# A change to a kernel

A Trainium2 kernel in Tile for eight cores. Each change is traced through the code before it is run; then its result is given, and at the end why.

## The inputs

From the reference program:

~~~python
D_MODEL = 1024
BATCH = 1
SEQ = 256
DEPTH = 1
MEM_LEN = 256
DA_HEADS = 4
DA_QK_DIM = 64
DA_V_DIM = 2 * DA_QK_DIM
DA_QK_WIDTH = DA_HEADS * 2 * DA_QK_DIM
DA_WIDTH = DA_HEADS * DA_V_DIM
Q_BLOCK = 128
HG_HEADS = 4
HG_K = 128
HG_V = 128
HG_WIDTH = HG_HEADS * HG_K
HG_CHUNK = 64
CA_HEADS = 4
CA_DIM = 128
CA_WIDTH = CA_HEADS * CA_DIM
N_BRANCH = 3
IN_WIDTHS = (DA_QK_WIDTH, DA_QK_WIDTH, DA_WIDTH,
             HG_WIDTH, HG_WIDTH, HG_HEADS * HG_V, HG_HEADS * HG_V,
             CA_WIDTH, N_BRANCH * D_MODEL)
IN_TOTAL = sum(IN_WIDTHS)
N_EXPERTS = 16
N_GROUPS = 4
EXPERTS_PER_GROUP = N_EXPERTS // N_GROUPS
TOP_K = 2
D_EXPERT = 512
EPS = 1e-6
kernel_name = "hybrid_diffattn_hgrn2_memxattn_groupmoe"
_drawn_inputs = setup_float32
def setup_float32(seed: int = 0) -> dict:
    key = jax.random.key(0)
    ks = jax.random.split(key, 20)
    f32 = jnp.float32
    D = D_MODEL
    n = lambda k, shape, s: jax.random.normal(k, shape, f32) * s
    return {
        "x": n(ks[0], (BATCH, SEQ, D), 1.0),
        "mem": n(ks[1], (BATCH, MEM_LEN, D), 1.0),
        "g_mix": 1.0 + n(ks[2], (DEPTH, D), 0.02),
        "w_in": n(ks[3], (DEPTH, D, IN_TOTAL), D ** -0.5),
        "da_lambda": n(ks[4], (DEPTH, 4, DA_QK_DIM), 0.1),
        "da_sub_g": 1.0 + n(ks[5], (DEPTH, DA_V_DIM), 0.02),
        "hg_lower_bounds": n(ks[6], (DEPTH, HG_WIDTH), 0.1),
        "hg_out_g": 1.0 + n(ks[7], (DEPTH, HG_V), 0.02),
        "g_mem": 1.0 + n(ks[8], (DEPTH, D), 0.02),
        "w_mem_kv": n(ks[9], (DEPTH, D, 2 * CA_WIDTH), D ** -0.5),
        "w_branch": n(ks[10], (DEPTH, N_BRANCH, DA_WIDTH, D), DA_WIDTH ** -0.5),
        "w_out": n(ks[11], (DEPTH, D, D), 0.5 * D ** -0.5),
        "g_ffn": 1.0 + n(ks[12], (DEPTH, D), 0.02),
        "w_router": n(ks[13], (D, N_EXPERTS), D ** -0.5),
        "router_bias": n(ks[14], (N_EXPERTS,), 0.01),
        "w_exp_gate": n(ks[15], (DEPTH, N_EXPERTS, D, D_EXPERT), D ** -0.5),
        "w_exp_up": n(ks[16], (DEPTH, N_EXPERTS, D, D_EXPERT), D ** -0.5),
        "w_exp_down": n(ks[17], (DEPTH, N_EXPERTS, D_EXPERT, D), 0.5 * D_EXPERT ** -0.5),
        "g_final": 1.0 + n(ks[18], (D,), 0.02),
    }
def setup_float32(seed=0):
    import zlib
    import numpy as np
    out = dict(_drawn_inputs(seed))
    spreads = {}
    factors = {'da_lambda': 58.724,
     'hg_out_g': 20.341,
     'g_mem': 8.0,
     'g_final': 8.447,
     'da_sub_g': 5.471,
     'g_ffn': 3.359}
    for name, (base, spread) in spreads.items():
        noise = np.random.default_rng([zlib.crc32(name.encode()), seed]).standard_normal(out[name].shape)
        drawn = base * np.exp(spread * noise) if base else spread * noise
        out[name] = __import__('jax').numpy.asarray(drawn.astype(out[name].dtype))
    for name, factor in factors.items():
        out[name] = (out[name] * factor).astype(out[name].dtype)
    return out
def setup_inputs():
    return {k: jnp.asarray(v).astype(jnp.bfloat16) for k, v in setup_float32(0).items()}
~~~

## The kernel

This version passes the check below. Parts that the changes do not touch are left out, as marked.

~~~python
import numpy as np
import ml_dtypes
from contextlib import ExitStack
from concourse import mybir
import concourse.bass as bass
from concourse.masks import make_identity
BF = mybir.dt.bfloat16
F32 = mybir.dt.float32
U32 = mybir.dt.uint32
ALU = mybir.AluOpType
ACT = mybir.ActivationFunctionType
AX = mybir.AxisListType
GROUPS = [list(range(8))]
EPS = 1e-6
NEG = -1e30
BIG = 1e30
ALL = ("core_a", "core_b", "hbm")
CAP = 64
OFF = 1024
def input_shard_spec():
    return {
        "w_branch": (None, None, None, ALL),
        "w_out": (None, ALL, None),
        "w_exp_gate": (None, ALL, None, None),
        "w_exp_up": (None, ALL, None, None),
        "w_exp_down": (None, ALL, None, None),
    }
SHARE = {"xsrc": "shl8", "w_d0": "hhl8", "w_d1": "shl8", "zs": "xt", "dS": "st", "hs": "st", "gt": "hho8", "ysel": "hE", "xs0": "hK", "h2T": "hkk", "aT": "hlf", "x3": "hvv", "PT": "hD", "mgH": "q0"}
# ... lines 29 to 65 left out
def kernel(tc, ins, outs):
# ... lines 67 to 69 left out
    NS = shared_np.shape[1]
# ... lines 71 to 76 left out
    with ExitStack() as ctx:
# ... lines 78 to 80 left out
        pt = ctx.enter_context(tc.psum_pool(name="pt", bufs=2))
        pm = ctx.enter_context(tc.psum_pool(name="pm", bufs=3))
        pa = ctx.enter_context(tc.psum_pool(name="pa", bufs=3))
        def sb(shape, dt, name):
            return ap.tile(shape, dt, name=name, tag=SHARE.get(name, name))
# ... lines 86 to 92 left out
        gcol = cp.tile([128, 2, 8], BF, name="gcol")
        nc.scalar.dma_start(out=gcol[:, 0, :], in_=ins["g_mix"][0].rearrange("(k p) -> p k", p=128))
        ld(out=xt[:, 1], in_=x[128:256, :])
        cs = cp.tile([128, NS], F32, name="cs")
        def wload(dst, src, off):
            return ld(out=dst, in_=src[:, :, bass.ds(off, 128)])
        def wtile(src, off, name):
            t = wp.tile([128, 8, 128], BF, name=name)
            if src is not None:
                wload(t[:], src, off)
            return t
# ... lines 104 to 109 left out
        BR = (1, 0, 2)
        w_gt = []
        st = sb([128, 2, 1024], BF, "st")
# ... lines 113 to 121 left out
        pc = cp.tile([128, 6], F32, name="pc")
        ld(out=pc[:], in_=percore_d[bass.ds(pid, 1)].rearrange("o p f -> p (o f)"))
        bias = cp.tile([128, 2, 256], BF, name="bias")
        ld(out=bias[:], in_=bias_d[bass.ds(pid, 1)].rearrange("o p j f -> p (o j) f"))
        ld(out=cs[:, 256:896], in_=shared_d[:, 256:896])
        lamt = cp.tile([128, 4, 64], BF, name="lamt")
        ld(out=lamt[:], in_=ins["da_lambda"][0:1].to_broadcast([128, 4, 64]))
        gd = cp.tile([128, 2], BF, name="gd")
# ... lines 130 to 132 left out
        w_br = wp.tile([128, 12, 128], BF, name="w_br")
        ld(out=w_br[:], in_=ins["w_branch"][0].rearrange("b (h p) n -> p (b h) n", p=128))
        w_o = wp.tile([128, 1024], BF, name="w_o")
        ld(out=w_o[:], in_=ins["w_out"][0])
        ld(out=cs[:, 896:], in_=shared_d[:, 896:])
        g8 = cp.tile([8, 128], BF, name="g8")
        ld(out=g8[:], in_=ins["g_ffn"][0].rearrange("(q f) -> q f", q=8))
        g4 = cp.tile([4, 256], BF, name="g4")
        ld(out=g4[:], in_=ins["g_final"][:].rearrange("(q f) -> q f", q=4))
        w_rt = wp.tile([128, 8, 16], BF, name="w_rt")
        ld(out=w_rt[:], in_=ins["w_router"].rearrange("(k p) e -> p k e", p=128))
        rb = cp.tile([32, 16], BF, name="rb")
        ld(out=rb[:], in_=ins["router_bias"][:].unsqueeze(0).to_broadcast([32, 16]))
        w_g = wp.tile([128, 2, 8, 512], BF, name="w_g")
        w_u = wp.tile([128, 2, 8, 512], BF, name="w_u")
        w_d = []
        chunks = []
        def after(i, j):
            tc.add_manual_dep(i.ins, j.ins.name, mybir.DependencyInfo(mybir.DependencyClass.Sync, mybir.DependencyReason.DATA), reason="pace")
        def wchunk(dst, src, dep=None):
            i = ld(out=dst, in_=src)
            if len(chunks) >= 2:
                after(i, chunks[-2])
            if dep is not None:
                after(i, dep)
            chunks.append(i)
        wsrc = []
        for e in range(2):
            for (wt, nm) in ((w_g, "w_exp_gate"), (w_u, "w_exp_up")):
                v = ins[nm][0, e].rearrange("(k p) n -> p k n", p=128)
                for q in range(2):
                    wsrc.append((wt[:, e, q * 4:q * 4 + 4], v[:, q * 4:q * 4 + 4]))
        def load_next(n, dep=None):
            for _ in range(n):
                if len(chunks) < 8:
                    wchunk(*wsrc[len(chunks)], dep)
                else:
                    e, q = (len(chunks) - 8) // 2, len(chunks) % 2
                    v = ins["w_exp_down"][0, e].rearrange("(k p) n -> p k n", p=128)
                    if q == 0:
                        w_d.append(sb([128, 4, 1024], BF, f"w_d{e}"))
                    wchunk(w_d[e][:, q * 2:q * 2 + 2], v[:, q * 2:q * 2 + 2], dep)
        load_next(4)
        o = 0
        def take(n):
            nonlocal o
            o += n
            return cs[:, o - n:o]
        ident = take(128)
# ... lines 182 to 190 left out
        permI = take(128)
        iota = take(CAP)
        halfc = pc[:, 0:1]
        yall = [sb([128, 8, 2, 128], BF, n) for n in ("yallH", "yallA0", "yallA1")]
        xrcv = sb([128, 2, 8, 128], F32, "xrcv")
        hall = sb([128, 2, 8, 128], BF, "hall")
        call = sb([128, 2, 16], F32, "call")
        zr = sb([128, 8, 256], BF, "zr")
        oall = [sb([128, 4, 256], BF, f"oall{t}") for t in range(2)]
        shared = [t[:] for t in yall] + [xrcv[:], hall[:], call[:], zr[:]] + [t[:] for t in oall]
        cc = ctx.enter_context(tc.collective(replica_groups=GROUPS, shared_outs=shared, sems=14))
        sems = list(cc.sems)
        def bcast8(dst, src, **pat):
            rs = sems.pop(0)
            inc = cc.remote_dma_broadcast_einops(dst, src, remote_sem=rs, **pat)
            return lambda: cc.wait_inc(rs, inc, acquire=[dst])
        ctx.enter_context(tc.manual_schedule(engines={mybir.EngineType.PE, mybir.EngineType.DVE, mybir.EngineType.Activation, mybir.EngineType.Pool}))
        V, G, A, T = nc.vector, nc.gpsimd, nc.scalar, nc.tensor
        wz = cp.tile([128, 512], BF, name="wz")
        V.memset(wz[:], 0.0)
        identb = cp.tile([128, 128], BF, name="identb")
        make_identity(nc, identb[:])
        mhalf = cp.tile([128, 1], F32, name="mhalf")
        G.memset(mhalf[:], -0.5)
        AT = sb([128, 6, 128], F32, "hAT")
        G.memset(AT[:, 4], 0.0)
        def warm(n):
            psw = pt.tile([128, 512], F32, name="psw", tag="pt")
            for i in range(n):
                T.matmul(psw[:], lhsT=wz[:, 0:128], rhs=wz[:], start=True, stop=True)
        def rsq_ts(dst, ss, n, mul=1.0):
            V.tensor_scalar(out=dst, in0=ss, scalar1=mul / n, scalar2=mul * EPS, op0=ALU.mult, op1=ALU.add)
        def rsq_pow(dst):
            G.tensor_tensor(out=dst, in0=dst, in1=mhalf[0:dst.shape[0]].to_broadcast(list(dst.shape)), op=ALU.pow)
        def gscale(out_, in_, s):
            G.tensor_scalar(out=out_, in0=in_, scalar1=s, scalar2=0.0, op0=ALU.mult, op1=ALU.add)
        def square(src, ss, scale=1.0):
            junk = ap.tile([128, 1024], BF, name="junk", tag="junk", bufs=2)
            n = src.shape[1]
            A.activation(junk[:, 0:n], src, ACT.Square, accum_out=ss, scale=scale)
        class Split:
            def __init__(self, src, hi, lo, g, name):
                self.src, self.hi, self.lo, self.g, self.name = src, hi, lo, g, name
                self.ps, self.prod = {}, []
            def tr(self, j, c):
                self.ps[j, c] = (pa if c else pt).tile([128, 4, 128], BF, name="ps_t", tag="pa" if c else "pt")
                for k in range(c * 4, c * 4 + 4):
                    T.transpose(self.ps[j, c][:, k - c * 4], self.src[:, j, k * 128:(k + 1) * 128], identb[:])
            def mul(self, j, c):
                sl = slice(c * 4, c * 4 + 4)
                if c == 0:
                    self.prod.append(ap.tile([128, 8, 128], F32, name="prod_" + self.name, tag="prod", bufs=2))
                V.tensor_tensor(out=self.prod[j][:, sl], in0=self.ps[j, c][:], in1=self.g[:, sl].unsqueeze(2).to_broadcast([128, 4, 128]), op=ALU.mult)
            def high(self, j, c):
                sl = slice(c * 4, c * 4 + 4)
                A.copy(self.hi[:, sl, j], self.prod[j][:, sl])
            def low(self, j, c, eng):
                sl = slice(c * 4, c * 4 + 4)
                eng.tensor_tensor(out=self.lo[:, sl, j], in0=self.prod[j][:, sl], in1=self.hi[:, sl, j], op=ALU.subtract)
        def mmT(ps, w, a, q):
            for k in range(8):
                T.matmul(ps, lhsT=w[:, k], rhs=a[q][:, k], start=(k == 0 and q == 0), stop=(k == 7 and q == 1))
        def mmN(ps, w, a, j, q):
            for k in range(8):
                T.matmul(ps, lhsT=a[q][:, k] if j is None else a[q][:, k, j], rhs=w[:, k], start=(k == 0 and q == 0 and not j), stop=(k == 7 and q == 1 and j != 0))
        def bc_diag(r, name):
            dg = ap.tile([128, 2, 128], F32, name="dg_" + name, tag="dg", bufs=1)
            for j in range(2):
                gscale(dg[:, j], ident, r[:, j:j + 1])
            return dg
        def bc_mm(dg):
            ps = pt.tile([128, 2, 128], F32, name="ps_bc", tag="pt")
            T.matmul(ps[:], lhsT=ones, rhs=dg[:], start=True, stop=True)
            return ps
        hhl8 = sb([128, 2, 8, 2, 128], BF, "hhl8")
        hx = (hhl8[:, 0], hhl8[:, 1])
        shl8 = sb([128, 2, 8, 2, 128], BF, "shl8")
        hs_ = (shl8[:, 0], shl8[:, 1])
        hho8 = sb([128, 2, 8, 128], BF, "hho8")
        ho = (hho8[:, 0], hho8[:, 1])
        R = sb([128, 2, 128], F32, "R")
        Rf = R[:].rearrange("p a b -> p (a b)")
        Rs = sb([128, 2, 128], F32, "Rs")
        rcol = sb([128, 2], F32, "rcol")
        rs_ = sb([128, 2], F32, "rs_")
        ssx = sb([128, 2], F32, "ssx")
        sss = sb([128, 2], F32, "sss")
        X = Split(xt, hx[0], hx[1], gcol[:, 0], "x")
        Y = Split(st, hs_[0], hs_[1], gcol[:, 1], "s")
        warm(5)
        square(xt[:, 0], ssx[:, 0:1])
        for j in range(2):
            for c in range(2):
                X.tr(j, c)
                X.mul(j, c)
                X.high(j, c)
        square(xt[:, 1], ssx[:, 1:2])
        for j in range(2):
            for c in range(2):
                X.low(j, c, V)
        rsq_ts(rcol[:], ssx[:], 1024)
        rsq_pow(rcol[:])
        dgx = bc_diag(rcol, "x")
        for q in range(2):
            V.tensor_copy(out=ho[q], in_=hx[q][:, :, bass.ds(role, 1), :].rearrange("p k o t -> p k (o t)"))
        psf = pm.tile([128, 256], F32, name="ps_f", tag="pm")
        psi = pm.tile([128, 2, 128], F32, name="ps_i", tag="pm")
        mmT(psf[:], w_hf, hx, 0)
        for j in range(2):
            mmN(psi[:, j], w_hi, hx, j, 0)
        mmT(psf[:], w_hf, hx, 1)
        psbx = bc_mm(dgx)
        A.copy(R[:], psbx[:])
        for j in range(2):
            mmN(psi[:, j], w_hi, hx, j, 1)
# ... lines 306 to 308 left out
        V.tensor_tensor(out=z[:], in0=psf[:], in1=Rf, op=ALU.mult)
        V.tensor_copy(out=Ro[:], in_=R[:, bass.ds(role, 1), :].rearrange("p o t -> p (o t)"))
        V.tensor_copy(out=ro[:], in_=rcol[:, bass.ds(role, 1)])
# ... lines 312 to 314 left out
        G.tensor_scalar(out=kk[:], in0=th[:], scalar1=-0.25, scalar2=0.25, op0=ALU.mult, op1=ALU.add)
        kko = sb([128, 128], F32, "hkko")
        G.tensor_copy(out=kko[:], in_=kk[:, bass.ds(role * 128, 128)])
        thc = sb([128, 256], F32, "hthc")
        V.tensor_scalar(out=thc[:], in0=th[:], scalar1=-0.99999988, scalar2=None, op0=ALU.max)
        vv = sb([128, 2, 128], F32, "hvv")
        for j in range(2):
            A.activation(vv[:, j], psi[:, j], ACT.Copy, scale=rcol[:, j:j + 1])
        vo = sb([128, 128], F32, "hvo")
        G.tensor_copy(out=vo[:], in_=vv[:, bass.ds(role, 1), :].rearrange("p o t -> p (o t)"))
        psq_ = pm.tile([128, 128], F32, name="ps_hq", tag="pm")
        for q in range(2):
            mmT(psq_[:], w_hq, ho, q)
        zq = sb([128, 128], F32, "hzq")
        V.tensor_tensor(out=zq[:], in0=psq_[:], in1=Ro[:], op=ALU.mult)
        eq = sb([128, 128], F32, "heq")
        A.activation(eq[:], zq[:], ACT.Tanh, scale=0.5)
        psg_ = pm.tile([128, 128], F32, name="ps_hg", tag="pm")
        for q in range(2):
            mmN(psg_[:], w_hg, ho, None, q)
        for j in range(2):
            for c in range(2):
                Y.tr(j, c)
        gz = sb([128, 128], F32, "hgz")
        V.tensor_scalar(out=gz[:], in0=psg_[:], scalar1=ro[:], scalar2=None, op0=ALU.mult)
        sg = sb([128, 128], F32, "hsg")
        A.activation(sg[:], gz[:], ACT.Tanh, scale=0.5)
        for j in range(2):
            square(st[:, j], sss[:, j:j + 1])
        qq = sb([128, 128], F32, "hqq")
        V.scalar_tensor_tensor(out=qq[:], in0=eq[:], scalar=1.0, in1=zq[:], op0=ALU.add, op1=ALU.mult)
        V.scalar_tensor_tensor(out=sg[:], in0=sg[:], scalar=1.0, in1=gz[:], op0=ALU.add, op1=ALU.mult)
        for j in range(2):
            for c in range(2):
                Y.mul(j, c)
                Y.high(j, c)
            if j == 0:
                rsq_ts(rs_[:], sss[:], 1024)
                rsq_pow(rs_[:])
                dgs = bc_diag(rs_, "s")
        lf = sb([128, 256], F32, "hlf")
        A.activation(lf[:], thc[:], ACT.Ln, bias=0.5, scale=0.5)
        junk = ap.tile([128, 1024], BF, name="junk", tag="junk", bufs=2)
        A.activation(junk[:, 0:1], mhalf[:], ACT.Exp)
        gt = sb([128, 3, 256], F32, "gt")
        gq = []
        for b in range(3):
            for q in range(2):
                for k in range(8):
                    gq.append((b, q, k))
        gps = {}
        def gates(n):
            for _ in range(min(n, len(gq))):
                b, q, k = gq.pop(0)
                if q == 0 and k == 0:
                    gps[b] = (pm if b else pt).tile([128, 256], F32, name="ps_gt", tag="pm" if b else "pt")
                T.matmul(gps[b][:], lhsT=w_gt[b][:, k], rhs=hx[q][:, k], start=(k == 0 and q == 0), stop=(k == 7 and q == 1))
        def gate_out(b):
            V.tensor_tensor(out=gt[:, b], in0=gps[b][:], in1=Rf, op=ALU.mult)
            A.activation(gt[:, b], gt[:, b], ACT.Tanh, scale=0.5)
        psqa = pm.tile([128, 256], F32, name="ps_q", tag="pm")
        for q in range(2):
            mmT(psqa[:], w_q, hx, q)
        gates(10)
        Y.low(0, 0, G)
        Y.low(0, 1, G)
        Y.low(1, 0, V)
        Y.low(1, 1, V)
        q0 = sb([128, 256], F32, "q0")
        V.tensor_tensor(out=q0[:], in0=psqa[:], in1=Rf, op=ALU.mult)
        qm = sb([128, 2, 256], F32, "qm")
        psk = pm.tile([128, 256], F32, name="ps_k", tag="pm")
        psv = pm.tile([128, 2, 128], F32, name="ps_v", tag="pm")
        mmT(psk[:], w_k, hs_, 0)
        for j in range(2):
            mmN(psv[:, j], w_v, hs_, j, 0)
        gdf = cp.tile([128, 2], F32, name="gdf")
        lp = cp.tile([128, 2, 64], F32, name="lp")
        lsum = cp.tile([128, 2], F32, name="lsum")
        lexp = cp.tile([128, 2], F32, name="lexp")
        nlam = cp.tile([128, 1], F32, name="nlam")
        G.tensor_tensor(out=lp[:], in0=lamt[:, 0:4:2, :], in1=lamt[:, 1:4:2, :], op=ALU.mult)
        lfo = sb([128, 128], F32, "hlfo")
        V.tensor_copy(out=lfo[:], in_=lf[:, bass.ds(role * 128, 128)])
        bo = sb([128, 128], F32, "hbo")
        V.tensor_tensor_scan(out=bo[:], data0=lfo[:], data1=lfo[:], initial=0.0, op0=ALU.add, op1=ALU.bypass)
        b1 = sb([128, 128], F32, "hb1")
        V.tensor_tensor_scan(out=b1[:], data0=lf[:, 0:128], data1=lf[:, 0:128], initial=0.0, op0=ALU.add, op1=ALU.bypass)
        D = sb([128, 5, 128], F32, "hD")
        for l, hf in enumerate((64, 32, 16, 8, 4)):
            v = bo[:].rearrange("p (n w) -> p n w", w=max(2 * hf, 8))
            w = v.shape[2]
            (G if l in (0, 2) else V).tensor_tensor(
                out=D[:, l].rearrange("p (n w) -> p n w", w=w), in0=v,
                in1=v[:, :, hf - 1:hf].to_broadcast([128, 128 // w, w]), op=ALU.subtract)
        for m in range(2):
            gscale(qm[:, m], q0[:], pc[:, 1 + m:2 + m])
        G.tensor_scalar(out=gdf[:, 0:1], in0=gd[:, 0:1], scalar1=pc[:, 4:5], scalar2=halfc, op0=ALU.mult, op1=ALU.add)
        gscale(gdf[:, 1:2], gd[:, 1:2], 0.5)
        V.tensor_reduce(out=lsum[:], in_=lp[:], axis=AX.X, op=ALU.add)
        mmT(psk[:], w_k, hs_, 1)
        psbs = bc_mm(dgs)
        for j in range(2):
            mmN(psv[:, j], w_v, hs_, j, 1)
        E = sb([128, 4, 128], F32, "hE")
        Q = sb([128, 6, 128], F32, "hQ")
        K = sb([128, 6, 128], F32, "hK")
        A.activation(D[:, 0:4], D[:, 0:4], ACT.Abs)
        A.copy(Rs[:], psbs[:])
        A.activation(E[:], D[:, 0:4], ACT.Exp, scale=-1.0)
        kT = sb([128, 256], F32, "kT")
        V.tensor_tensor(out=kT[:], in0=psk[:], in1=Rs[:].rearrange("p a b -> p (a b)"), op=ALU.mult)
# ... lines 427 to 431 left out
        G.tensor_tensor(out=K[:, 0:4], in0=E[:], in1=kko[:].unsqueeze(1).to_broadcast([128, 4, 128]), op=ALU.mult)
        G.tensor_tensor(out=K[:, 4], in0=K[:, 4], in1=kko[:], op=ALU.mult)
        G.tensor_tensor(out=K[:, 5], in0=K[:, 5], in1=kk[:, 0:128], op=ALU.mult)
        av = sb([128, 2, 128], F32, "av")
        for j in range(2):
            A.activation(av[:, j], psv[:, j], ACT.Copy, scale=rs_[:, j:j + 1])
        S = sb([128, 2, 2, 256], F32, "dS")
        mx = sb([128, 2, 2], F32, "dmx")
        l2 = sb([128, 2, 2], F32, "dl2")
        psS = []
        V.tensor_tensor(out=Q[:, 0:4], in0=E[:], in1=qq[:].unsqueeze(1).to_broadcast([128, 4, 128]), op=ALU.mult)
        for j in range(2):
            psS.append(pa.tile([128, 2, 256], F32, name="psS", tag="pa"))
            T.matmul(psS[j][:], lhsT=identb[:], rhs=bias[:, j].unsqueeze(1).to_broadcast([128, 2, 256]), start=True, stop=False)
            for m in range(2):
                T.matmul(psS[j][:, m], lhsT=qm[:, m, j * 128:(j + 1) * 128], rhs=kT[:], start=False, stop=(m == 1))
            V.tensor_reduce(out=mx[:, j], in_=psS[j][:], axis=AX.X, op=ALU.max, negate=True)
            for m in range(2):
                A.activation(S[:, j, m], psS[j][:, m], ACT.Exp, bias=mx[:, j, m:m + 1], accum_out=l2[:, j, m:m + 1])
            if j == 0:
                V.tensor_tensor(out=Q[:, 4], in0=Q[:, 4], in1=qq[:], op=ALU.mult)
                V.scalar_tensor_tensor(out=Q[:, 5], in0=Q[:, 5], scalar=halfc, in1=qq[:], op0=ALU.mult, op1=ALU.mult)
        G.tensor_tensor(out=nlam[:], in0=lexp[:, 1:2], in1=lexp[:, 0:1], op=ALU.subtract)
        G.tensor_scalar(out=nlam[:], in0=nlam[:], scalar1=1.0, scalar2=-0.2, op0=ALU.mult, op1=ALU.add)
        gscale(nlam[:], nlam[:], pc[:, 3:4])
        psA = pa.tile([128, 4, 128], F32, name="psA", tag="pa")
        for l in range(4):
            T.matmul(psA[:, l], lhsT=K[:, l], rhs=Q[:, l], start=True, stop=True)
        psB = pa.tile([128, 2, 128], F32, name="psB", tag="pa")
        for l in range(2):
            T.matmul(psB[:, l], lhsT=K[:, 4 + l], rhs=Q[:, 4 + l], start=True, stop=True)
        V.tensor_tensor(out=AT[:, 0:4], in0=psA[:], in1=masks.rearrange("p (a b) -> p a b", a=4), op=ALU.mult)
        V.copy_predicated(AT[:, 4], dmask.bitcast(U32), psB[:, 0])
        A.copy(AT[:, 5], psB[:, 1])
        qselb = cp.tile([4, 128], BF, name="qselb")
        G.tensor_copy(out=qselb[:], in_=qsel[0:4])
        qsel8b = cp.tile([8, 128], BF, name="qsel8b")
        G.tensor_copy(out=qsel8b[:], in_=qsel8[0:8])
        w_rf = wp.tile([128, 8, 16], F32, name="w_rf")
        G.tensor_copy(out=w_rf[:], in_=w_rt[:])
        rbp = cp.tile([32, 16], F32, name="rbp")
        G.tensor_scalar(out=rbp[:], in0=rb[:], scalar1=1.0, scalar2=0.5, op0=ALU.mult, op1=ALU.add)
        pick = cp.tile([128, 240], BF, name="pick")
        G.memset(pick[:], 0.0)
        G.tensor_copy(out=pick[:, 112:128], in_=identb[:, bass.ds(pid * 16, 16)])
        m1 = sb([32, 8], F32, "m1")
        G.memset(m1[:], NEG)
        ltrib = cp.tile([128, 128], BF, name="ltrib")
        G.tensor_copy(out=ltrib[:], in_=ltri)
        onesb = cp.tile([128, 128], BF, name="onesb")
        G.tensor_copy(out=onesb[:], in_=ones)
        offb = cp.tile([128, 128], BF, name="offb")
# ... lines 484 to 487 left out
        V.scalar_tensor_tensor(out=rat[:], in0=li[:, :, 1], scalar=nlam[:], in1=l2[:, :, 0], op0=ALU.mult, op1=ALU.mult)
        for j in range(2):
            V.scalar_tensor_tensor(out=S[:, j, 0], in0=S[:, j, 1], scalar=rat[:, j:j + 1], in1=S[:, j, 0], op0=ALU.mult, op1=ALU.add)
        pso = pa.tile([128, 128], F32, name="pso", tag="pa")
        def hg_out(ls):
            for l in ls:
                T.matmul(pso[:], lhsT=AT[:, l], rhs=vv[:, 0] if l == 5 else vo[:], start=(l == 0), stop=(l == 5))
# ... lines 495 to 497 left out
        pvt = [pa.tile([128, 2, 128], F32, name="pvt0", tag="pa"), pt.tile([128, 2, 128], F32, name="pvt1", tag="pt")]
        PT = sb([128, 2, 2, 128], F32, "PT")
# ... lines 500 to 503 left out
        V.tensor_copy(out=PT[:, 0], in_=pvt[0][:])
# ... lines 505 to 509 left out
        pvo = pa.tile([128, 2, 128], F32, name="pvo", tag="pa")
# ... lines 511 to 515 left out
        V.scalar_tensor_tensor(out=yb[:], in0=pso[:], scalar=ssh[:], in1=sg[:], op0=ALU.mult, op1=ALU.mult)
# ... lines 517 to 520 left out
        psth = pa.tile([128, 128], F32, name="psth", tag="pa")
        T.transpose(psth[:], yb[:], ident)
        rsq_ts(ssa[:], ssa[:], 128)
        G.tensor_tensor(out=ssa[:], in0=ssa[:], in1=pc[:, 5:6].to_broadcast([128, 2]), op=ALU.pow)
        V.tensor_scalar(out=ysrc[:, 0, 0], in0=psth[:], scalar1=gdf[:, 1:2], scalar2=None, op0=ALU.mult)
        V.scalar_tensor_tensor(out=ysrc[:, 0, 1], in0=psth[:], scalar=gdf[:, 1:2], in1=ysrc[:, 0, 0], op0=ALU.mult, op1=ALU.subtract)
# ... lines 527 to 529 left out
        psta = [pa.tile([128, 128], F32, name="psta0", tag="pa"), pt.tile([128, 128], F32, name="psta1", tag="pt")]
# ... lines 531 to 543 left out
        psb = pt.tile([128, 2, 128], F32, name="ps_b", tag="pt")
# ... lines 545 to 550 left out
        V.scalar_tensor_tensor(out=mgH[:], in0=gt[:, 0], scalar=1.0, in1=psb[:].rearrange("p a b -> p (a b)"), op0=ALU.add, op1=ALU.mult)
        xsrc = sb([128, 2, 1024], F32, "xsrc")
        A2A = dict(rearrange="R (S a) (q f) -> S (q a) R f", sizes={"S": 8, "a": 16, "q": 8, "f": 128})
        psbs_ = []
        for t in range(2):
            got_a[t]()
            psbs_.append([pt.tile([128, 128], F32, name="ps_b", tag="pt"),
                          (pa if t else pm).tile([128, 128], F32, name="ps_c", tag="pa" if t else "pm")])
# ... lines 559 to 563 left out
        pso_ = [(pa if t else pm).tile([128, 512], F32, name=f"ps_o{t}{c}", tag="pa" if t else "pm") for t in range(2) for c in range(2)]
        mhls = []
        for t in range(2):
            tsl = slice(t * 128, (t + 1) * 128)
            mg = sb([128, 3, 128], F32, f"mg{t}")
            mhl = sb([128, 2, 128], BF, f"mhl{t}")
# ... lines 570 to 580 left out
        for t in range(2):
            if t:
                V.tensor_scalar(out=xsrc[:, t, 0:512], in0=pso_[t * 2][:], scalar1=0.5, scalar2=None, op0=ALU.mult)
            else:
                A.activation(xsrc[:, t, 0:512], pso_[t * 2][:], ACT.Copy, scale=0.5)
            A.activation(xsrc[:, t, 512:1024], pso_[t * 2 + 1][:], ACT.Copy, scale=0.5)
            got_x.append(bcast8(xrcv[:, t], xsrc[:, t], **A2A))
        psq = pt.tile([128, 384], F32, name="psq", tag="pt")
        T.matmul(psq[:, 0:128], lhsT=qsel8b[:], rhs=g8[:], start=True, stop=True)
        T.matmul(psq[:, 128:384], lhsT=qselb[:], rhs=g4[:], start=True, stop=True)
        gf = cp.tile([128, 384], F32, name="gf")
        A.copy(gf[:], psq[:])
        gN, gP = gf[:, 0:128], gf[:, 128:384]
        psx = [pm.tile([128, 128], F32, name="psx", tag="pm") for t in range(2)]
# ... lines 595 to 603 left out
        pst = [pa.tile([128, 128], F32, name="ps_ht", tag="pa") for t in range(2)]
        h2b = sb([128, 2, 128], BF, "h2b")
        psn = []
        HALL = dict(repeat="R (b a) f -> S (R a) b f", sizes={"a": 16, "b": 8})
        def norm(t):
            T.transpose(pst[t][:], x2g[:, t], ident)
            psn.append(pa.tile([128, 1], F32, name="psn", tag="pa"))
            T.matmul(psn[t][:], lhsT=bsumN, rhs=ss2[:, t:t + 1], start=True, stop=True)
            A.copy(h2T[:, :, t], pst[t][:].rearrange("p (q a) -> p q a", q=8))
        for t in range(2):
            got_x[t]()
            xs = sb([128, 3, 128], F32, f"xs{t}")
            n = 3 + t
            for r in range(n):
                T.matmul(psx[t][:], lhsT=ident, rhs=xrcv[:, t, r], start=False, stop=(r == n - 1))
            if t:
                norm(0)
            G.tensor_tensor(out=xs[:, 2], in0=xrcv[:, t, 6], in1=xrcv[:, t, 7], op=ALU.add)
            i_xs = V.tensor_tensor(out=xs[:, 0], in0=xrcv[:, t, n], in1=xrcv[:, t, n + 1], op=ALU.add)
            if t == 0:
                load_next(3, i_xs)
                V.tensor_tensor(out=xs[:, 0], in0=xs[:, 0], in1=xrcv[:, t, 5], op=ALU.add)
            V.tensor_tensor(out=xs[:, 0], in0=xs[:, 0], in1=xs[:, 2], op=ALU.add)
            if t:
                rsq_ts(r2[:, 0:1], psn[0][:], 1024)
                rsq_pow(r2[:, 0:1])
                gscale(h2b[:, 0], x2g[:, 0], r2[:, 0:1])
                got_hall = [bcast8(hall[:, 0], h2b[:, 0], **HALL)]
            V.tensor_tensor(out=x2n[:, t], in0=psx[t][:], in1=xs[:, 0], op=ALU.add)
            square(x2n[:, t], ss2[:, t:t + 1])
            V.tensor_tensor(out=x2g[:, t], in0=x2n[:, t], in1=gN, op=ALU.mult)
        T.transpose(pst[1][:], x2g[:, 1], ident)
        psn32 = pt.tile([32, 1], F32, name="psn32", tag="pt")
        for t in range(2):
            T.matmul(psn32[:], lhsT=bsum32[t], rhs=ss2[:, t:t + 1], start=(t == 0), stop=(t == 1))
        psn.append(pa.tile([128, 1], F32, name="psn", tag="pa"))
        T.matmul(psn[1][:], lhsT=bsumN, rhs=ss2[:, 1:2], start=True, stop=True)
        A.copy(h2T[:, :, 1], pst[1][:].rearrange("p (q a) -> p q a", q=8))
        rsq_ts(r32[:], psn32[:], 1024, mul=4.0)
        rsq_ts(r2[:, 1:2], psn[1][:], 1024)
        rsq_pow(r32[:])
        rsq_pow(r2[:, 1:2])
        psl = pt.tile([32, 16], F32, name="psl", tag="pt")
        for q in range(8):
            T.matmul(psl[:], lhsT=h2T[:, q].rearrange("p t a -> p (t a)"), rhs=w_rf[:, q], start=(q == 0), stop=(q == 7))
        psP = pm.tile([128, 256], F32, name="psP", tag="pm")
        for t in range(2):
            for h in range(2):
                T.matmul(psP[t * 64:(t + 1) * 64, h * 128:(h + 1) * 128], lhsT=permI[:, h * 64:(h + 1) * 64], rhs=x2n[:, t], start=True, stop=True)
        warm(7)
        sc = sb([32, 16], F32, "sc")
        A.activation(sc[:], psl[:], ACT.Tanh, scale=r32[:])
        nr32 = sb([32, 1], F32, "nr32")
        V.tensor_scalar(out=nr32[:], in0=r32[:], scalar1=-2.0, scalar2=None, op0=ALU.mult)
        sel = sb([32, 4, 4], F32, "sel")
        i_sel = V.scalar_tensor_tensor(out=sel[:].rearrange("p a b -> p (a b)"), in0=sc[:], scalar=0.5, in1=rbp[:], op0=ALU.mult, op1=ALU.add)
        se = sb([32, 4, 4], F32, "se")
        sef = se[:].rearrange("p a b -> p (a b)")
        A.activation(sef, psl[:], ACT.Exp, scale=nr32[:])
        V.tensor_reduce(out=m1[:, 0:4], in_=sel[:], axis=AX.X, op=ALU.max)
        A.activation(h2b[:, 1], x2g[:, 1], ACT.Copy, scale=r2[:, 1:2])
        got_hall.append(bcast8(hall[:, 1], h2b[:, 1], **HALL))
        junk = ap.tile([128, 1024], BF, name="junk", tag="junk", bufs=2)
        A.activation(junk[:, 0:1], mhalf[:], ACT.Silu)
        V.tensor_scalar(out=sef, in0=sef, scalar1=1.0, scalar2=1e36, op0=ALU.add, op1=ALU.min)
        sel2 = sb([32, 4, 4], F32, "sel2")
        V.match_replace(out=sel2[:].rearrange("p a b -> p (a b)"), in_to_replace=m1[:], in_values=sel[:].rearrange("p a b -> p (a b)"), imm_value=NEG)
        V.reciprocal(sef, sef)
        m2 = sb([32, 4], F32, "m2")
        V.tensor_reduce(out=m2[:], in_=sel2[:], axis=AX.X, op=ALU.max)
        gs = sb([32, 4], F32, "gs")
        V.tensor_tensor(out=gs[:], in0=m1[:, 0:4], in1=m2[:], op=ALU.add)
        eqm = sb([32, 4, 4], F32, "eqm")
        V.tensor_tensor(out=eqm[:], in0=sel[:], in1=m2[:].unsqueeze(2).to_broadcast([32, 4, 4]), op=ALU.is_ge)
        gm = sb([32, 1], F32, "gm")
        V.tensor_reduce(out=gm[:], in_=gs[:], axis=AX.X, op=ALU.max)
        V.tensor_tensor(out=eqm[:], in0=eqm[:], in1=se[:], op=ALU.mult)
        cw = sb([32, 4, 4], F32, "cw")
        load_next(3, V.scalar_tensor_tensor(out=cw[:], in0=gs[:].unsqueeze(2).to_broadcast([32, 4, 4]), scalar=gm[:], in1=eqm[:],
                                            op0=ALU.is_ge, op1=ALU.mult))
        got_call = bcast8(call[:], cw[:].rearrange("p a b -> p (a b)"), repeat="R (t a) e -> S (R a) t e", sizes={"a": 16, "t": 2})
        x2 = sb([128, 256], F32, "x2")
        A.copy(x2[:], psP[:])
        for got in got_hall:
            got()
        got_call()
        mskb = sb([128, 2, 2], BF, "mskb")
        V.tensor_scalar(out=mskb[:], in0=call[:, :, bass.ds(pid * 2, 2)], scalar1=0.0, scalar2=None, op0=ALU.is_gt)
        cmyb = sb([128, 2, 2], BF, "cmyb")
        wsum = sb([128, 2], F32, "wsum")
        psp = pt.tile([128, 2, 2], F32, name="psp", tag="pt")
        T.matmul(psp[:], lhsT=ltrib[:], rhs=mskb[:], start=True, stop=False)
        T.matmul(psp[:], lhsT=offb[:], rhs=mskb[:], start=False, stop=False)
        T.matmul(psp[:, 1], lhsT=onesb[:], rhs=mskb[:, 0], start=False, stop=True)
        cnt = sb([1, 2, 2], F32, "cnt")
        psc = pa.tile([1, 2, 2], F32, name="psc", tag="pa")
        T.matmul(psc[:], lhsT=onesb[:, 0:1], rhs=mskb[:], start=True, stop=True)
        warm(1)
        zs = sb([128, 2, 1024], BF, "zs")
        sel1 = sb([128, 2, 2, CAP], BF, "sel1")
        hs = sb([128, 8, 2, CAP], BF, "hs")
        scT = sb([128, 2, 128], BF, "scT")
        wslot = sb([128, 1], F32, "wslot")
        aT = sb([128, 2, 4, CAP], BF, "aT")
        ysel = sb([128, 1024], BF, "ysel")
        def gather(slot, pools):
            V.tensor_tensor(out=sel1[:].rearrange("p t e c -> p (t e) c"), in0=iota.unsqueeze(1).to_broadcast([128, 4, CAP]),
                            in1=slot.rearrange("p t e -> p (t e)").unsqueeze(2).to_broadcast([128, 4, CAP]), op=ALU.is_equal)
            n = 8 // len(pools)
            psg_ = [p.tile([128, n, 128], F32, name="ps_g", tag=tag) for p, tag in pools]
            for c in range(len(pools)):
                for k in range(n):
                    for t in range(2):
                        T.matmul(psg_[c][:, k], lhsT=hall[:, t, c * n + k], rhs=sel1[:, t], start=(t == 0), stop=(t == 1))
            pst2 = pt.tile([128, 2, 128], BF, name="ps_sc", tag="pt")
            for t in range(2):
                T.transpose(pst2[:, t], sel1[:, t].rearrange("p e c -> p (e c)"), identb[:])
            return [(hs[:, c * n:(c + 1) * n].rearrange("p a b c -> p (a b c)"), psg_[c][:].rearrange("p a b -> p (a b)"))
                    for c in range(len(pools))] + [(scT[:], pst2[:])]
        def slot_weights():
            psw_ = pt.tile([128, 1], F32, name="ps_cw", tag="pt")
            for e in range(2):
                for t in range(2):
                    T.matmul(psw_[e * CAP:(e + 1) * CAP, :], lhsT=sel1[:, t, e], rhs=cmyb[:, t, e:e + 1], start=(t == 0), stop=(t == 1))
            return wslot[:], psw_[:]
        slots = sb([128, 2, 2], F32, "slots")
        over = sb([1, 2], mybir.dt.int32, "over")
        for n, (dst, src) in enumerate(gather(psp[:], [(pm, "pm")] * 3 + [(pa, "pa")])):
            if n in (1, 3):
                A.copy(dst, src)
            else:
                V.tensor_copy(out=dst, in_=src)
        V.tensor_reduce(out=wsum[:], in_=call[:], axis=AX.X, op=ALU.add)
        V.reciprocal(wsum[:], wsum[:])
        V.tensor_tensor(out=cmyb[:], in0=call[:, :, bass.ds(pid * 2, 2)], in1=wsum[:].unsqueeze(2).to_broadcast([128, 2, 2]), op=ALU.mult)
        V.tensor_copy(out=slots[:], in_=psp[:])
        V.tensor_copy(out=cnt[:], in_=psc[:])
        V.tensor_tensor(out=cnt[:, 0], in0=cnt[:, 0], in1=cnt[:, 1], op=ALU.add)
        V.tensor_scalar(out=over[:], in0=cnt[:, 0], scalar1=float(CAP) + 0.5, scalar2=None, op0=ALU.is_ge)
        V.tensor_tensor(out=over[:, 0:1], in0=over[:, 0:1], in1=over[:, 1:2], op=ALU.max)
        psd = [(p.tile([128, 256], F32, name=f"ps_d{c}", tag=tag)) for c, (p, tag) in enumerate([(pm, "pm")] * 3 + [(pt, "pt")])]
        for e, fs in ((0, range(4)), (1, range(2)), (1, range(2, 4))):
            psg = pa.tile([128, 2, len(fs), CAP], F32, name="psg", tag="pa")
            for j, wt in enumerate((w_g, w_u)):
                for i, f in enumerate(fs):
                    for k in range(8):
                        T.matmul(psg[:, j, i], lhsT=wt[:, e, k, f * 128:(f + 1) * 128], rhs=hs[:, k, e], start=(k == 0), stop=(k == 7))
            if e == 0:
                dst, src = slot_weights()
                V.tensor_copy(out=dst, in_=src)
            ex = ap.tile([128, 4, CAP], F32, name="ex", tag="ex", bufs=2)
            A.activation(ex[:, 0:len(fs)], psg[:, 0], ACT.Silu)
            V.tensor_tensor(out=aT[:, e, fs[0]:fs[-1] + 1], in0=ex[:, 0:len(fs)], in1=psg[:, 1], op=ALU.mult)
        def down(c, fs):
            for f in fs:
                for e in range(2):
                    T.matmul(psd[c][e * CAP:(e + 1) * CAP, :], lhsT=aT[:, e, f], rhs=w_d[e][:, f, c * 256:(c + 1) * 256], start=(f == 0), stop=(f == 3))
        zpool = [(pa, "pa"), (pa, "pa"), (pa, "pa"), (pm, "pm"), (pm, "pm"), (pt, "pt"), (pa, "pa"), (pa, "pa")]
        def weigh(c):
            y_ = ysel[:, c * 256:(c + 1) * 256]
            if c % 2:
                A.activation(y_, psd[c][:], ACT.Copy, scale=wslot[:])
            else:
                V.tensor_scalar(out=y_, in0=psd[c][:], scalar1=wslot[:], scalar2=None, op0=ALU.mult)
        def scatter(c, t):
            p, tag = zpool.pop(0)
            ps = p.tile([128, 256], F32, name="ps_z", tag=tag)
            T.matmul(ps[:], lhsT=scT[:, t], rhs=ysel[:, c * 256:(c + 1) * 256], start=True, stop=True)
            (V.tensor_copy if len(zpool) % 2 else A.copy)(zs[:, t, c * 256:(c + 1) * 256], ps[:])
        for c in range(3):
            down(c, range(2))
        for c in range(3):
            down(c, range(2, 4))
        for c in range(3):
            weigh(c)
        scatter(0, 0)
        scatter(1, 0)
        down(3, range(4))
        more = nc.values_load(over[0:1, 0:1], min_val=0, max_val=1)
        weigh(3)
        for c, t in ((2, 0), (0, 1), (3, 0), (1, 1), (2, 1), (3, 1)):
            scatter(c, t)
        with tc.If(more > 0, preferred_fallthrough_block=False):
            am = ap.tile([128, 512], BF, name="am", tag="mg0")
            ex = ap.tile([128, 512], F32, name="exm", tag="xsrc")
            with tc.For_i(0, 256 // CAP - 1):
                V.tensor_scalar(out=slots[:], in0=slots[:], scalar1=-float(CAP), scalar2=None, op0=ALU.add)
                for e_ in gather(slots[:], [(pm, "pm")] * 2):
                    A.copy(*e_)
                A.copy(*slot_weights())
                psgu = [pm.tile([128, 512], F32, name="ps_gu", tag="pm") for j in range(2)]
                for j, wt in enumerate((w_g, w_u)):
                    for e in range(2):
                        for k in range(8):
                            T.matmul(psgu[j][e * CAP:(e + 1) * CAP, :], lhsT=hs[:, k, e], rhs=wt[:, e, k], start=(k == 0), stop=(k == 7))
                A.activation(ex[:], psgu[0][:], ACT.Silu)
                V.tensor_tensor(out=am[:], in0=ex[:], in1=psgu[1][:], op=ALU.mult)
                psa_ = pt.tile([128, 4, 2, CAP], BF, name="ps_a", tag="pt")
                for f in range(4):
                    T.transpose(psa_[:, f].rearrange("p e c -> p (e c)"), am[:, f * 128:(f + 1) * 128], identb[:])
                A.copy(aT[:].rearrange("p e f c -> p f e c"), psa_[:])
                psd = [pm.tile([128, 512], F32, name="ps_dx", tag="pm") for c in range(2)]
                for e in range(2):
                    for c in range(2):
                        for f in range(4):
                            T.matmul(psd[c][e * CAP:(e + 1) * CAP, :], lhsT=aT[:, e, f], rhs=w_d[e][:, f, c * 512:(c + 1) * 512], start=(f == 0), stop=(f == 3))
                for c in range(2):
                    A.activation(ysel[:, c * 512:(c + 1) * 512], psd[c][:], ACT.Copy, scale=wslot[:])
                for t in range(2):
                    for c in range(2):
                        z_ = zs[:, t, c * 512:(c + 1) * 512]
                        ps = pa.tile([128, 512], F32, name="ps_z", tag="pa")
                        T.matmul(ps[:], lhsT=scT[:, t], rhs=ysel[:, c * 512:(c + 1) * 512], start=True, stop=True)
                        V.tensor_tensor(out=z_, in0=ps[:], in1=z_, op=ALU.add)
        got_z = [bcast8(zr[t * 64:(t + 1) * 64], zs[:, t], rearrange="R (S a) (q f) -> S (q a) R f", sizes={"S": 8, "a": 16, "q": 4, "f": 256}) for t in range(2)]
        psz = [pm.tile([128, 128], F32, name="psz", tag="pm") for h in range(2)]
        ss3 = sb([128, 2], F32, "ss3")
        for h in range(2):
            T.matmul(psz[h][:], lhsT=ident, rhs=x2[:, h * 128:(h + 1) * 128], start=True, stop=False)
        warm(2)
        for got in got_z:
            got()
        for h in range(2):
            for r in range(8):
                T.matmul(psz[h][:], lhsT=identb[:], rhs=zr[:, r, h * 128:(h + 1) * 128], start=False, stop=(r == 7))
            square(psz[h][:], ss3[:, h:h + 1])
        psn3 = pt.tile([128, 1], F32, name="psn3", tag="pt")
        for h in range(2):
            T.matmul(psn3[:], lhsT=bsum, rhs=ss3[:, h:h + 1], start=(h == 0), stop=(h == 1))
        x3 = sb([128, 256], F32, "x3")
        r3 = sb([128, 1], F32, "r3")
        hsl = [slice(h * 128, (h + 1) * 128) for h in range(2)]
        V.tensor_tensor(out=x3[:, hsl[0]], in0=psz[0][:], in1=gP[:, hsl[0]], op=ALU.mult)
        rsq_ts(r3[:], psn3[:], 1024)
        rsq_pow(r3[:])
        V.tensor_tensor(out=x3[:, hsl[1]], in0=psz[1][:], in1=gP[:, hsl[1]], op=ALU.mult)
        ob = sb([128, 256], BF, "ob")
        V.tensor_scalar(out=ob[:], in0=x3[:], scalar1=r3[:], scalar2=None, op0=ALU.mult)
        pieces = [(t, a, a + 2) for t in range(2) for a in (0, 2)]
        got_o = [bcast8(oall[t][:, a:b], ob[t * 64 + a * 16:t * 64 + b * 16], repeat="R (b a) f -> S (R a) b f", sizes={"a": 16, "b": b - a}) for t, a, b in pieces]
        for n, (t, a, b) in enumerate(pieces):
            got_o[n]()
            (nc.scalar if n % 2 else nc.sync).dma_start(out=out[0][t * 128:(t + 1) * 128, a * 256:b * 256], in_=oall[t][:, a:b].rearrange("p q f -> p (q f)"))
~~~

## The check

Each version is built for the chip and then run in the instruction-level simulator with its race detector on. The run must end, and the outputs must be finite and agree with the reference within bounds. A version can fail by a data race, a semaphore race, a deadlock, NaN or inf, wrong values, a read of memory that it has not written, or a refusal by the build. The simulator fills memory that was never written with NaN and refuses most reads of bytes that still belong to an earlier tile. Tile gives a tile its slot at its first write; tiles of one tag take their slots in the order in which the code first writes them, while other ready work may be reordered; a deadlock over slots is found when the kernel is built.

## Change 1, to the kernel above

~~~diff
--- before.py
+++ after.py
@@ -255,8 +255,8 @@
                 T.matmul(ps, lhsT=a[q][:, k] if j is None else a[q][:, k, j], rhs=w[:, k], start=(k == 0 and q == 0 and not j), stop=(k == 7 and q == 1 and j != 0))
         def bc_diag(r, name):
             dg = ap.tile([128, 2, 128], F32, name="dg_" + name, tag="dg", bufs=1)
-            for j in range(2):
-                gscale(dg[:, j], ident, r[:, j:j + 1])
+            gscale(dg[:, 0], ident, r[:, 0:1])
+            V.tensor_scalar(out=dg[:, 1], in0=ident, scalar1=r[:, 1:2], scalar2=None, op0=ALU.mult)
             return dg
         def bc_mm(dg):
             ps = pt.tile([128, 2, 128], F32, name="ps_bc", tag="pt")
@@ -287,7 +287,7 @@
         square(xt[:, 1], ssx[:, 1:2])
         for j in range(2):
             for c in range(2):
-                X.low(j, c, V)
+                X.low(j, c, V if j else G)
         rsq_ts(rcol[:], ssx[:], 1024)
         rsq_pow(rcol[:])
         dgx = bc_diag(rcol, "x")
@@ -329,6 +329,7 @@
         V.tensor_tensor(out=zq[:], in0=psq_[:], in1=Ro[:], op=ALU.mult)
         eq = sb([128, 128], F32, "heq")
         A.activation(eq[:], zq[:], ACT.Tanh, scale=0.5)
+        square(st[:, 0], sss[:, 0:1])
         psg_ = pm.tile([128, 128], F32, name="ps_hg", tag="pm")
         for q in range(2):
             mmN(psg_[:], w_hg, ho, None, q)
@@ -339,8 +340,7 @@
         V.tensor_scalar(out=gz[:], in0=psg_[:], scalar1=ro[:], scalar2=None, op0=ALU.mult)
         sg = sb([128, 128], F32, "hsg")
         A.activation(sg[:], gz[:], ACT.Tanh, scale=0.5)
-        for j in range(2):
-            square(st[:, j], sss[:, j:j + 1])
+        square(st[:, 1], sss[:, 1:2])
         qq = sb([128, 128], F32, "hqq")
         V.scalar_tensor_tensor(out=qq[:], in0=eq[:], scalar=1.0, in1=zq[:], op0=ALU.add, op1=ALU.mult)
         V.scalar_tensor_tensor(out=sg[:], in0=sg[:], scalar=1.0, in1=gz[:], op0=ALU.add, op1=ALU.mult)
@@ -348,10 +348,8 @@
             for c in range(2):
                 Y.mul(j, c)
                 Y.high(j, c)
-            if j == 0:
-                rsq_ts(rs_[:], sss[:], 1024)
-                rsq_pow(rs_[:])
-                dgs = bc_diag(rs_, "s")
+        rsq_ts(rs_[:], sss[:], 1024)
+        rsq_pow(rs_[:])
         lf = sb([128, 256], F32, "hlf")
         A.activation(lf[:], thc[:], ACT.Ln, bias=0.5, scale=0.5)
         junk = ap.tile([128, 1024], BF, name="junk", tag="junk", bufs=2)
@@ -377,9 +375,10 @@
             mmT(psqa[:], w_q, hx, q)
         gates(10)
         Y.low(0, 0, G)
-        Y.low(0, 1, G)
+        Y.low(0, 1, V)
         Y.low(1, 0, V)
         Y.low(1, 1, V)
+        dgs = bc_diag(rs_, "s")
         q0 = sb([128, 256], F32, "q0")
         V.tensor_tensor(out=q0[:], in0=psqa[:], in1=Rf, op=ALU.mult)
         qm = sb([128, 2, 256], F32, "qm")
@@ -615,9 +614,9 @@
             xs = sb([128, 3, 128], F32, f"xs{t}")
             n = 3 + t
             for r in range(n):
+                if r == 3:
+                    norm(0)
                 T.matmul(psx[t][:], lhsT=ident, rhs=xrcv[:, t, r], start=False, stop=(r == n - 1))
-            if t:
-                norm(0)
             G.tensor_tensor(out=xs[:, 2], in0=xrcv[:, t, 6], in1=xrcv[:, t, 7], op=ALU.add)
             i_xs = V.tensor_tensor(out=xs[:, 0], in0=xrcv[:, t, n], in1=xrcv[:, t, n + 1], op=ALU.add)
             if t == 0:
@@ -650,7 +649,7 @@
         for t in range(2):
             for h in range(2):
                 T.matmul(psP[t * 64:(t + 1) * 64, h * 128:(h + 1) * 128], lhsT=permI[:, h * 64:(h + 1) * 64], rhs=x2n[:, t], start=True, stop=True)
-        warm(7)
+        warm(6)
         sc = sb([32, 16], F32, "sc")
         A.activation(sc[:], psl[:], ACT.Tanh, scale=r32[:])
         nr32 = sb([32, 1], F32, "nr32")
@@ -741,7 +740,8 @@
         V.tensor_tensor(out=cnt[:, 0], in0=cnt[:, 0], in1=cnt[:, 1], op=ALU.add)
         V.tensor_scalar(out=over[:], in0=cnt[:, 0], scalar1=float(CAP) + 0.5, scalar2=None, op0=ALU.is_ge)
         V.tensor_tensor(out=over[:, 0:1], in0=over[:, 0:1], in1=over[:, 1:2], op=ALU.max)
-        psd = [(p.tile([128, 256], F32, name=f"ps_d{c}", tag=tag)) for c, (p, tag) in enumerate([(pm, "pm")] * 3 + [(pt, "pt")])]
+        COLS = [(0, 256), (256, 512), (512, 768), (768, 896), (896, 1024)]
+        psd = [(p.tile([128, b - a], F32, name=f"ps_d{c}", tag=tag)) for c, ((a, b), (p, tag)) in enumerate(zip(COLS, [(pm, "pm")] * 3 + [(pt, "pt")] * 2))]
         for e, fs in ((0, range(4)), (1, range(2)), (1, range(2, 4))):
             psg = pa.tile([128, 2, len(fs), CAP], F32, name="psg", tag="pa")
             for j, wt in enumerate((w_g, w_u)):
@@ -757,32 +757,34 @@
         def down(c, fs):
             for f in fs:
                 for e in range(2):
-                    T.matmul(psd[c][e * CAP:(e + 1) * CAP, :], lhsT=aT[:, e, f], rhs=w_d[e][:, f, c * 256:(c + 1) * 256], start=(f == 0), stop=(f == 3))
+                    T.matmul(psd[c][e * CAP:(e + 1) * CAP, :], lhsT=aT[:, e, f], rhs=w_d[e][:, f, slice(*COLS[c])], start=(f == 0), stop=(f == 3))
         zpool = [(pa, "pa"), (pa, "pa"), (pa, "pa"), (pm, "pm"), (pm, "pm"), (pt, "pt"), (pa, "pa"), (pa, "pa")]
         def weigh(c):
-            y_ = ysel[:, c * 256:(c + 1) * 256]
+            y_ = ysel[:, slice(*COLS[c])]
             if c % 2:
                 A.activation(y_, psd[c][:], ACT.Copy, scale=wslot[:])
             else:
                 V.tensor_scalar(out=y_, in0=psd[c][:], scalar1=wslot[:], scalar2=None, op0=ALU.mult)
-        def scatter(c, t):
-            p, tag = zpool.pop(0)
-            ps = p.tile([128, 256], F32, name="ps_z", tag=tag)
-            T.matmul(ps[:], lhsT=scT[:, t], rhs=ysel[:, c * 256:(c + 1) * 256], start=True, stop=True)
-            (V.tensor_copy if len(zpool) % 2 else A.copy)(zs[:, t, c * 256:(c + 1) * 256], ps[:])
+        def scatter(c):
+            for t in range(2):
+                p, tag = zpool.pop(0)
+                ps = p.tile([128, 256], F32, name="ps_z", tag=tag)
+                T.matmul(ps[:], lhsT=scT[:, t], rhs=ysel[:, c * 256:(c + 1) * 256], start=True, stop=True)
+                (A.copy if t else V.tensor_copy)(zs[:, t, c * 256:(c + 1) * 256], ps[:])
         for c in range(3):
             down(c, range(2))
         for c in range(3):
             down(c, range(2, 4))
         for c in range(3):
             weigh(c)
-        scatter(0, 0)
-        scatter(1, 0)
+        scatter(0)
         down(3, range(4))
+        down(4, range(4))
         more = nc.values_load(over[0:1, 0:1], min_val=0, max_val=1)
         weigh(3)
-        for c, t in ((2, 0), (0, 1), (3, 0), (1, 1), (2, 1), (3, 1)):
-            scatter(c, t)
+        weigh(4)
+        for c in range(1, 4):
+            scatter(c)
         with tc.If(more > 0, preferred_fallthrough_block=False):
             am = ap.tile([128, 512], BF, name="am", tag="mg0")
             ex = ap.tile([128, 512], F32, name="exm", tag="xsrc")
@@ -815,14 +817,13 @@
                         ps = pa.tile([128, 512], F32, name="ps_z", tag="pa")
                         T.matmul(ps[:], lhsT=scT[:, t], rhs=ysel[:, c * 512:(c + 1) * 512], start=True, stop=True)
                         V.tensor_tensor(out=z_, in0=ps[:], in1=z_, op=ALU.add)
-        got_z = [bcast8(zr[t * 64:(t + 1) * 64], zs[:, t], rearrange="R (S a) (q f) -> S (q a) R f", sizes={"S": 8, "a": 16, "q": 4, "f": 256}) for t in range(2)]
+        got_z = bcast8(zr[:], zs[:].rearrange("p t d -> p (t d)"), rearrange="R (S a) (b f) -> S (b a) R f", sizes={"S": 8, "a": 16, "b": 8, "f": 256})
         psz = [pm.tile([128, 128], F32, name="psz", tag="pm") for h in range(2)]
         ss3 = sb([128, 2], F32, "ss3")
         for h in range(2):
             T.matmul(psz[h][:], lhsT=ident, rhs=x2[:, h * 128:(h + 1) * 128], start=True, stop=False)
         warm(2)
-        for got in got_z:
-            got()
+        got_z()
         for h in range(2):
             for r in range(8):
                 T.matmul(psz[h][:], lhsT=identb[:], rhs=zr[:, r, h * 128:(h + 1) * 128], start=False, stop=(r == 7))
~~~

### Trace

1. Hunks in order.
 - `bc_diag`: `dg[:, 1]` moves from Pool to Vector; tag "dg", bufs=1.
 - `X.low`: the j=0 pieces move to Pool; `hx[1]`, tag "prod".
 - `square(st[:, 0], ...)` moves ahead of the `psg_` matmuls; `sss`, tag "junk".
 - `rsq_ts`/`rsq_pow` on `rs_` move after the Y loop, and `dgs = bc_diag(rs_, "s")` after the `Y.low` calls; `Y.low(0, 1)` goes to Vector.
 - `norm(0)` moves inside the `r` loop at r == 3; `psx[1]`, `pst[0]`, `psn[0]`, tag "pa".
 - `warm(7)` becomes `warm(6)`; tag "pt".
 - `COLS`: five `psd` tiles, three in "pm" and two in "pt"; `down`, `weigh` and `scatter` are re-indexed.
 - `got_z`: two broadcasts become one; `zr`, `zs`, one semaphore fewer.

2. Is the new Vector operand in `bc_diag` legal and ordered? `V.tensor_scalar(out=dg[:, 1], in0=ident, scalar1=r[:, 1:2], scalar2=None, op0=ALU.mult)` has one SBUF tensor and a [128,1] fp32 scalar, all from partition 0. It gives the same product as `gscale`, which adds 0.0. Its reads of `rcol` follow Pool's `rsq_pow(rcol[:])`, a dependency that Tile tracks. Vector waits there on Pool, and Pool's `rsq_pow` waits on Vector's earlier `rsq_ts`, so no cycle forms. For the second use, the slot of "dg" frees once `bc_mm(dgx)` has read it; that matmul precedes the new `dgs` on PE and depends on nothing later.

3. Does `X.low` on Pool break `hx` or "prod"? Trips j=0, c=0 and 1 read `prod[0]` and `hi[:, sl, 0]`, both SBUF, and write `lo[:, sl, 0]`; no PSUM operand reaches Pool. The mix of fp32 and bf16 in with bf16 out is the elementwise subtract that `Y.low(0, 0, G)` also issues. Readers `mmT(psf[:], w_hf, hx, 1)` and the `ho` copy use `hx[1]` under the same tile, so they wait for both engines. `prod_s` trip 0 takes the slot of `prod_x[0]` after Pool's reads; Pool's two subtracts come before `rsq_pow` on its queue and need nothing from Y. Closed.

4. Are `sss` and `rs_` complete before their use? Scalar writes `sss[:, 0:1]` early and `sss[:, 1:2]` after `sg`; `rsq_ts(rs_[:], sss[:], 1024)` now stands after both. `bc_diag(rs_, "s")` follows `rsq_pow`; the next readers are `psbs = bc_mm(dgs)` and `scale=rs_[:, j:j + 1]` for `av`, further down. The early square needs only `st`, whose load stands far above (its lines are left out). "junk" is only written, by Scalar, so its two slots free by themselves.

5. Could the new Vector order deadlock around `dgs`? Vector: Y.mul x4, `rsq_ts(rs_)`, three `Y.low`, `dg[:, 1]` (needs Pool's pow), `q0`. Pool: pow, `Y.low(0,0)`, `dg[:, 0]`. Pool's pow needs only `rsq_ts`; `Y.low(0,0)` needs Scalar's `Y.high(0,0)`, which needs the first mul. PE: `psqa`, ten gate matmuls (`gps[0]` in "pt", `gps[1]` not yet), then `psk`, `psv`. The four Y transposes held two "pt" slots and two "pa"; the muls release them before `gps[0]` needs one. `ps_bc` takes the other "pt" slot. Every edge points backward.

6. Does `norm(0)` inside the accumulation of `psx[1]` disturb it? At t=0, n=3, r=0..2, so r never equals 3. At t=1, n=4: r=0,1,2 accumulate, then the transpose into `pst[0]` and the matmul into `psn[0]`, then r=3 with stop. By the Trainium skill's PSUM page, a starting matmul clears written bits over its own bank and quadrants only; `psx[1]` is a "pm" tile while `pst[0]` and `psn[0]` are "pa", so the bits of `psx[1]` stay set. `x2g[:, 0]` and `ss2[:, 0:1]` were produced at the end of trip t=0, and Vector's x2n there waits only on `psx[0]`. First writes in "pa" stay pst0, psn0, pst1, psn1. Sums unchanged.

7. Do five `psd` tiles fit? "pm" has 3 slots: `psd0..2`. "pt" has 2: first writes run psp, psw (warm), pst2, psw_, psd3, psd4. psp stays until `V.tensor_copy(out=slots[:], in_=psp[:])`; the other slot passes psw to pst2 (freed by the `scT` copy) to psw_ (freed by the `wslot` copy on Vector). Both copies stand before `down(3)` in program order and depend on nothing after it, so psd3 and psd4 get the two slots. Shapes: `COLS[3]` gives 128 columns, 768:896, and `COLS[4]` gives 896:1024, matching [128,128] tiles; each is under a 2 KiB bank.

8. Does `zpool` hand out a slot still held for ever? Eight pops: scatter(0) pa, pa; scatter(1) pa, pm; scatter(2) pm, pt; scatter(3) pa, pa. The first "pm" needs one of psd0, psd1 and psd2, freed by `weigh(0)`, `weigh(1)` or `weigh(2)`; the second needs another of them. The "pt" pop needs psd3 or psd4, and `weigh(3)` (Scalar) and `weigh(4)` (Vector) are issued before `scatter(1)`. On Scalar: weigh1, the copy of (0,1), weigh3, the copy of (1,1). On Vector: weigh0, weigh2, the copy of (0,0), weigh4, the copy of (1,0). Neither puts a weigh behind a copy that needs it. The last two "pa" pops follow copies of scatter(0).

9. Is every column of `ysel` and `zs` written before being read? weigh 0 to 4 cover 0:256, 256:512, 512:768, 768:896, 896:1024. `scatter(3)` reads 768:1024 after both weighs, one from each engine, and Tile waits on both. Loop c=0, then 1..3, each t=0,1, gives all eight pieces of `zs`. The rebinding of `psd` inside `tc.If` comes after the last call of `weigh` or `down`.

10. Does the merged broadcast deliver the same layout? Source [128, 2048], b=8, f=256: b = t*4 + q. Destination partition is b*16 + a = t*64 + q*16 + a, the old place; free dims R, f are [8, 256] as `zr`. "(S a)" is 8*16 = 128. The acquire list is `zr[:]`, the entire tile that `psz` reads, and a single semaphore with its own `inc` covers it. Removed with the block: one wait on the other half, whose bytes the new wait includes. Semaphores: the popped total falls by one against 14, so the list cannot run empty.

11. `warm(6)` writes a "pt" tile that nothing reads; the chain psl, psw, psp is unchanged.

12. Forecast: no fault found. The riskiest new access is the second "pt" tile `psd4` beside `psd3` with a "pt" scatter behind them; `weigh(3)` and `weigh(4)` ahead of `for c in range(1, 4)` close it. The merged `zr` mapping agrees by arithmetic. A pass is expected.

Verdict before the run: it passes the check (chance of passing: 88 in 100).

### Result

The version passed the check.

## Why change 1 passed

A near version was refused by the build:

~~~text
ValueError: I-404: Engine Pool is invalid for TensorScalarPtr instruction. Must be DVE. A scalar_tensor_tensor runs only on the Vector engine (DVE), and the compiler refuses the program. Use nc.vector.scalar_tensor_tensor
~~~

From that version to this one:

~~~diff
--- before.py
+++ after.py
@@ -330,4 +330,5 @@
         eq = sb([128, 128], F32, "heq")
         A.activation(eq[:], zq[:], ACT.Tanh, scale=0.5)
+        square(st[:, 0], sss[:, 0:1])
         psg_ = pm.tile([128, 128], F32, name="ps_hg", tag="pm")
         for q in range(2):
@@ -340,6 +341,4 @@
         sg = sb([128, 128], F32, "hsg")
         A.activation(sg[:], gz[:], ACT.Tanh, scale=0.5)
-        junkp = ap.tile([128, 1024], BF, name="junkp", tag="mg0")
-        G.scalar_tensor_tensor(out=junkp[:], in0=st[:, 0], scalar=1.0, in1=st[:, 0], op0=ALU.mult, op1=ALU.mult, accum_out=sss[:, 0:1])
         square(st[:, 1], sss[:, 1:2])
         qq = sb([128, 128], F32, "hqq")
~~~

The rule that decides the case comes from the message: a `scalar_tensor_tensor` runs only on the Vector engine, and the build refuses it on Pool.

The change spreads work over Pool, Vector and Scalar, so the place where it could most easily break is the engine given to each moved operation. The near version computed the first sum of squares with `G.scalar_tensor_tensor(out=junkp[:], ..., accum_out=sss[:, 0:1])`, and the message names that class of instruction on Pool. This version writes the same bytes with `square(st[:, 0], sss[:, 0:1])`, an `A.activation` with `accum_out`, as the old loop did. The operations it does move to Pool are `tensor_tensor` subtracts on SBUF (`X.low` for j = 0), a form that `Y.low(0, 0, G)` already issues.

The value is also in time: `rsq_ts(rs_[:], sss[:], 1024)` now stands after both squares, and `dgs = bc_diag(rs_, "s")` after `rsq_pow(rs_[:])`.

Elsewhere, `weigh(3)` and `weigh(4)` stand before `for c in range(1, 4)`, so the "pt" scatter tile can get a slot. The single broadcast maps b = t*4 + q to partition t*64 + q*16 + a, as the two did. A run on a chip: not run.

The trace in hindsight. No step states the rule of the message. Steps 7 and 8 carry the slot argument, which the near version shares: they follow the two "pt" slots to `psd3` and `psd4` and show both weighs ahead of the scatter that needs one. Steps 2 to 4 place `dg[:, 1]`, `X.low` for j = 0 and the early square on engines that accept them. Step 6 is false where it says that x2n "waits only on `psx[0]`": the line also reads `in1=xs[:, 0]`, which contains Pool's sum `xs[:, 2]`; the conclusion stands, since both are issued earlier. Step 4's source load rests on left-out lines. Step 10's claim that the semaphore list cannot run empty holds without them: the version before passed, and this one pops one semaphore fewer. The result settles that the build finds no slot deadlock and that the merged broadcast gives values within bounds.

To carry over. When a change moves an operation to Pool, check that Pool accepts that instruction: by the message here, a `scalar_tensor_tensor` is refused there, while the `tensor_tensor` subtract on SBUF of `X.low` is built.
